# A change to a kernel

A Trainium2 kernel in Tile. Each change is traced through the code before it is run; then its result is given, and at the end why.

## The inputs

From the reference program:

~~~python
D_MODEL = 1024
BATCH = 1
SEQ = 256
DEPTH = 2
HEAD_DIM = 64
ROPE_THETA = 10000.0
NORM_EPS = 1e-6
Q_BLOCK = 128
NEG_INF = -1e30
FORCE_SELECT = 1e9
NSA_HEADS = 8
NSA_KV_GROUPS = 2
NSA_HEADS_PER_GROUP = NSA_HEADS // NSA_KV_GROUPS
NSA_CMP_LEN = 32
NSA_CMP_STRIDE = 16
NSA_SEL_LEN = 64
NSA_SEL_TOPK = 16
NSA_WINDOW = 512
NSA_BRANCHES = 3
MOBA_HEADS = 8
MOBA_BLOCK = 256
MOBA_TOPK = 3
MEM_LEN = 256
MEM_HEADS = 4
RET_HEADS = 4
RET_QK_DIM = D_MODEL // RET_HEADS
RET_V_DIM = 2 * D_MODEL // RET_HEADS
RET_CHUNK = 128
NSA_Q_W = NSA_HEADS * HEAD_DIM
NSA_KV_W = NSA_KV_GROUPS * HEAD_DIM
MOBA_W = MOBA_HEADS * HEAD_DIM
MEM_W = MEM_HEADS * HEAD_DIM
RET_QK_W = RET_HEADS * RET_QK_DIM
RET_V_W = RET_HEADS * RET_V_DIM
EVEN_SPLITS = (NSA_Q_W, NSA_KV_W, NSA_KV_W, NSA_KV_W, NSA_KV_W, NSA_KV_W, NSA_KV_W,
               NSA_BRANCHES * NSA_HEADS, NSA_Q_W,
               MOBA_W, MOBA_W, MOBA_W, MOBA_W,
               MEM_W, MEM_W)
def setup_inputs(seed: int = 0) -> dict:
    key = jax.random.key(seed)
    ks = jax.random.split(key, 24)
    def nrm(k, shape, scale):
        return jax.random.normal(k, shape, jnp.float32) * scale
    def gain(k):
        return 1.0 + nrm(k, (D_MODEL,), 0.02)
    x = nrm(ks[0], (BATCH, SEQ, D_MODEL), 1.0)
    mem = nrm(ks[1], (BATCH, MEM_LEN, D_MODEL), 1.0)
    positions = jnp.broadcast_to(jnp.arange(SEQ, dtype=jnp.int32)[None, :], (BATCH, SEQ))
    cmp_in = NSA_CMP_LEN * HEAD_DIM
    return {
        'x': x,
        'mem': mem,
        'positions': positions,
        'l0_norm_g': gain(ks[2]),
        'l0_w_in': nrm(ks[3], (D_MODEL, EVEN_IN_W), D_MODEL ** -0.5),
        'l0_nsa_gate_b': nrm(ks[4], (NSA_BRANCHES * NSA_HEADS,), 0.1),
        'l0_cmp_pe_k': nrm(ks[5], (NSA_CMP_LEN, HEAD_DIM), 0.1),
        'l0_cmp_w1_k': nrm(ks[6], (NSA_CMP_LEN, HEAD_DIM, HEAD_DIM), cmp_in ** -0.5),
        'l0_cmp_w2_k': nrm(ks[7], (HEAD_DIM, HEAD_DIM), HEAD_DIM ** -0.5),
        'l0_cmp_pe_v': nrm(ks[8], (NSA_CMP_LEN, HEAD_DIM), 0.1),
        'l0_cmp_w1_v': nrm(ks[9], (NSA_CMP_LEN, HEAD_DIM, HEAD_DIM), cmp_in ** -0.5),
        'l0_cmp_w2_v': nrm(ks[10], (HEAD_DIM, HEAD_DIM), HEAD_DIM ** -0.5),
        'l0_w_mem_kv': nrm(ks[11], (D_MODEL, 2 * MEM_W), D_MODEL ** -0.5),
        'l0_w_out': nrm(ks[12], (EVEN_OUT_W, D_MODEL), EVEN_OUT_W ** -0.5),
        'l1_norm_g': gain(ks[13]),
        'l1_w_in': nrm(ks[14], (D_MODEL, ODD_IN_W), D_MODEL ** -0.5),
        'l1_w_mem_kv': nrm(ks[15], (D_MODEL, 2 * MEM_W), D_MODEL ** -0.5),
        'l1_w_out': nrm(ks[16], (ODD_OUT_W, D_MODEL), ODD_OUT_W ** -0.5),
        'mem_norm_g': gain(ks[17]),
        'final_norm_g': gain(ks[18]),
    }
def setup_inputs(seed=0):
    import zlib
    import numpy as np
    out = dict(_drawn_inputs(seed))
    spreads = {}
    factors = {'l0_norm_g': 8.0,
     'l0_nsa_gate_b': 8.0,
     'l0_cmp_pe_k': 8.0,
     'l0_cmp_pe_v': 4.818,
     'l1_norm_g': 2.733,
     'l1_w_mem_kv': 3.138,
     'mem_norm_g': 8.0,
     'final_norm_g': 2.912}
    for name, (base, spread) in spreads.items():
        noise = np.random.default_rng([zlib.crc32(name.encode()), seed]).standard_normal(out[name].shape)
        drawn = base * np.exp(spread * noise) if base else spread * noise
        out[name] = jnp.asarray(drawn.astype(out[name].dtype))
    for name, factor in factors.items():
        out[name] = (out[name] * factor).astype(out[name].dtype)
    return out
~~~

## The kernel

This version passes the check below. Parts that the changes do not touch are left out, as marked.

~~~python
from contextlib import ExitStack
import numpy as np
import concourse.bass as bass
import concourse.tile as tile
from concourse import mybir
from concourse._compat import with_exitstack
F32 = mybir.dt.float32
F32R = mybir.dt.float32r
I32 = mybir.dt.int32
AF = mybir.ActivationFunctionType
ALU = mybir.AluOpType
AX = mybir.AxisListType
P = 128
T = 256
D = 1024
KT = 8
EPS = 1e-6
NV = 8
NS = 8
NRAW = 6
CUT = 256
BANKS = {"pj": 3, "tr": 1, "s": 2, "t": 1, "o": 1}
NEG = -1e30
MAGIC = 12582912.0
PI_LO = 3.1415925
C1 = 6.28125
C2 = 0.0019350051879882812
C3 = 2 * np.pi - C1 - C2
C_ID = 0
C_CAUSAL = 128
C_CMP = 512
C_TMASK = 542
# ... lines 33 to 38 stand in the diff
V_PEK = 40
V_PEV = 72
V_END = 104
@with_exitstack
def trunk(
    ctx: ExitStack,
    tc: tile.TileContext,
    xT: bass.AP,
    memT: bass.AP,
    xtok: bass.AP,
    memtok: bass.AP,
    pos: bass.AP,
    posrow: bass.AP,
    vec: bass.AP,
    cst: bass.AP,
    decay: bass.AP,
    w1: bass.AP,
    w2: bass.AP,
    grow: bass.AP,
    w512: bass.AP,
    w280: bass.AP,
    wout: bass.AP,
    out: bass.AP,
):
    nc = tc.nc
    sb = ctx.enter_context(tc.tile_pool(name="sb", bufs=1))
    pp = ctx.enter_context(tc.tile_pool(name="pp", bufs=4, space=bass.MemoryType.PSUM))
    V, S, G, PE = nc.vector, nc.scalar, nc.gpsimd, nc.tensor
    count = [0]
    def tl(tag, shape, bufs=1, dt=F32):
        count[0] += 1
        return sb.tile(shape, dt, tag=tag, bufs=bufs, name=f"{tag}_{count[0]}")
    def bank(tag):
        count[0] += 1
        return pp.tile([P, 512], F32, tag=tag, bufs=BANKS[tag], name=f"{tag}_{count[0]}")
    def load(t, src):
        nc.sync.dma_start(t, src)
        return t
# ... lines 77 to 80 left out
    def side_by_side(todo, *others):
        for i, (out, lhs, rhs, start, stop, *shared) in enumerate(todo):
            ins = PE.matmul(out, lhs, rhs, start=start, stop=stop, skip_group_check=bool(shared))
            if i == 0:
                after(ins, *others)
            else:
                tc.keep_in_program_order(ins)
# ... lines 88 to 90 left out
        V.tensor_scalar(i1, v.bitcast(I32), 1, None, op0=ALU.logical_shift_right)
        V.tensor_scalar(y.bitcast(I32), i1, -1.0, 1597463007.0, op0=ALU.mult, op1=ALU.add)
        for _ in range(3):
# ... lines 94 to 96 left out
    def split(raw, cols, tag=None):
        hi = tl(tag or "whi", [P, 1024], NV if tag else 4, F32R)[:, :cols]
        lo = tl(tag or "wlo", [P, 1024], NV if tag else 4, F32R)[:, :cols]
        S.copy(hi, raw)
        V.tensor_tensor(lo, raw, hi.bitcast(F32), ALU.subtract)
        return hi, lo
    def units(src, idx, cols):
        for u in range(4):
            raw = ahead.pop(0) if ahead else load(tl("raw", [P, 1024], NRAW)[:, : 2 * cols], src[idx + u // 2][:, (u % 2) * 2 * cols : (u % 2 + 1) * 2 * cols])
            wh, wl = split(raw, 2 * cols)
            yield 2 * u, wh, wl
    def mm3(ps, lh, ll, rh, rl, start, stop, shared=False):
        PE.matmul(ps, lh, rh, start=start, stop=False, skip_group_check=shared)
        PE.matmul(ps, lh, rl, start=False, stop=False, skip_group_check=shared)
        PE.matmul(ps, ll, rh, start=False, stop=stop, skip_group_check=shared)
    def project(src, idx, lhs, cols=512, tag="pj"):
        hi, lo = lhs
        ps = [bank(tag) for _ in range(2)]
        for k0, wh, wl in units(src, idx, cols):
# ... lines 116 to 122 left out
    def turned_unit(ps, lhs, wh, wl, kts, cts):
        hi, lo = lhs
        for ct in cts:
            for j, kt in enumerate(kts):
                c = slice(j * 512 + ct * P, j * 512 + ct * P + P)
                mm3(ps[ct // 2][:, (ct % 2) * T : (ct % 2 + 1) * T], wh[:, c], wl[:, c], hi[:, kt], lo[:, kt],
                    kt == 0 and ct % 2 == 0, kt == KT - 1, True)
    def project_turned(src, idx, lhs):
        ps = [bank("pj") for _ in range(2)]
        for kt, wh, wl in units(src, idx, 512):
            turned_unit(ps, lhs, wh, wl, (kt, kt + 1), range(4))
        return ps
    def project_rows(src, idx, lhs, cols=512):
        hi, lo = lhs
        ps = [bank("pj") for _ in range(2)]
        ws = list(units(src, idx, cols))
        for tok in range(2):
# ... lines 140 to 165 left out
        hi, lo = lhs
        ps = [bank("pj") for _ in range(2)]
        for k0, wh, wl in units(src, idx, 512):
# ... lines 169 to 185 left out
        hi, lo = lhs
        ps = bank("pj")
        for kt, wh, wl in halves(src, idx, half):
# ... lines 189 to 196 left out
    def spread(col, dst):
        b = bank("tr")
        for tok in range(2):
            PE.matmul(b[:, tok * P : (tok + 1) * P], col[:, tok : tok + 1].to_broadcast([P, P]), ident,
                      start=True, stop=True)
        V.tensor_copy(dst, b[:, :T])
    def transposes(blocks, tag="t"):
        b = bank(tag)
        for i, a in enumerate(blocks):
            PE.transpose(b[:, i * P : (i + 1) * P], a, ident)
        return b[:, : P * len(blocks)]
# ... lines 208 to 220 left out
        for kt in kts:
# ... lines 222 to 231 left out
    vect = tl("vec", [P, V_END])
    cpak = tl("cst", [P, C_END])
    ident = cpak[:, C_ID : C_ID + P]
# ... lines 235 to 238 left out
    xh, xl = xb[:, 0], xb[:, 1]
    yn = tl("y", [P, 2, 4, T], 2, F32R)
    ym = tl("ym", [P, 2, 2, T], 1, F32R)
# ... lines 242 to 244 left out
    ps_k = [bank("s") for _ in range(2)]
    xraw = [tl("v4", [P, D], NV).rearrange("p (k t) -> p k t", k=4) for _ in range(2)]
    first = [tl("raw", [P, 1024], NRAW) for _ in range(2)]
    n0, k0 = w512[0], w512[2]
    with tc.manual_schedule(engines={mybir.EngineType.SP, mybir.EngineType.Activation}):
# ... lines 250 to 270 left out
        for tok in range(2):
# ... lines 272 to 274 left out
    for _ in range(9):
        PE.matmul(wb[:, :P], warm, warm, start=True, stop=True)
    def first_columns(w, kt, c0, n):
        wh, wl = split(w, n)
# ... lines 279 to 283 left out
        for j, kt in enumerate(kts):
# ... lines 285 to 288 left out
    for kt in range(2):
# ... lines 290 to 304 left out
    rstd0 = tl("rstd0", [P, 2])
    rq0 = tl("rq0", [P, 2])
    rb0 = tl("rb", [P, T], 2)
    def row_scale(rows, rstd, width):
        ss = tl("ss", [P, 2], 2)
        for tok in range(2):
            S.activation(rows[tok], rows[tok], AF.Square, accum_out=ss[:, tok : tok + 1])
        V.tensor_scalar(ss, ss, 1.0 / width, EPS, op0=ALU.mult, op1=ALU.add)
        rsqrt(rstd, ss, 2)
    names = ["nz", "ksw", "nq", "e0", "m0", "mz", "mq", "mk", "mv", "e1", "m1",
             "rq0", "rk0", "rv0", "rz0", "rv1", "rz1", "rq1", "rk1", "rv2", "rz2", "rv3", "rz3"]
    W = {n: 2 * i for i, n in enumerate(names)}
    row_scale(xrow, rstd0, D)
    V.tensor_scalar(rq0, rstd0, 0.125, None, op0=ALU.mult)
# ... lines 319 to 322 left out
    cs = tl("trig", [P, 320], 2)
# ... lines 324 to 327 left out
    for tok in range(2):
# ... lines 329 to 336 left out
    S.activation(cs, ang, AF.Sin, scale=0.5)
    S.activation(cs, cs, AF.Square)
    S.activation(cs, cs, AF.Copy, scale=-2.0, bias=1.0)
    tabs = {}
    for name, rs in (("q", rq0), ("k", rstd0)):
        ct = tl("ct" + name, [P, 2, 32])
        st = tl("st" + name, [P, 2, 2, 32])
        for tok in range(2):
# ... lines 345 to 348 left out
        tabs[name] = (ct, st)
    def pair_of(ps):
        return ps.rearrange("p (k t) -> p k t", k=2) if len(ps.shape) == 2 else ps
    def gate_path(ps, rb, szT):
        z = tl("tmp2", [P, 512], 3).rearrange("p (k t) -> p k t", k=2)
        V.scalar_tensor_tensor(z, pair_of(ps), 0.5,
                               rb.unsqueeze(1).to_broadcast([P, 2, T]), op0=ALU.mult, op1=ALU.mult)
        S.activation(szT, z, AF.Tanh)
        V.scalar_tensor_tensor(szT, szT, 1.0, z, op0=ALU.add, op1=ALU.mult)
    def scaled(ps, rb, scale, dst):
        V.scalar_tensor_tensor(dst, pair_of(ps), scale,
                               rb.unsqueeze(1).to_broadcast([P, 2, T]), op0=ALU.mult, op1=ALU.mult)
    def pair_half(hh):
        return slice(64 * hh, 64 * hh + 64)
    szn = tl("v4", [P, 4, T], NV)
# ... lines 364 to 366 left out
        for tok in range(2):
# ... lines 368 to 370 left out
    def heads(ps, name):
        dst = tl("v4", [P, 4, T], NV)
        rot_transpose(ps, name, lambda b, ts: S.copy(dst[:, :, ts], b))
        return dst
    SPAN = (slice(0, P), slice(P, 3 * P))
    WHOLE = (slice(0, T), slice(T, 2 * T))
    read = []
    def pair_scores(q, k, spans):
        s = [bank("s") for _ in range(2)]
        side_by_side([(s[hh][:, a], q[pair_half(hh), tok * P : tok * P + P], k[pair_half(hh), : a.stop - a.start], True, True)
                      for tok, a in enumerate(spans) for hh in range(2)], *read)
        read.clear()
        return [[s[hh][:, a] for a in spans] for hh in range(2)], s
    def causal_weights(ss, gate):
        p = tl("p", [P, 2, 512], 3)
        mx = tl("mx", [P, 2, 2], 3)
        sm = tl("sm", [P, 2, 2], 3)
        for hh in range(2):
            for tok, a in enumerate(SPAN):
                seen = V.tensor_tensor_reduce(p[:, hh, a], ss[hh][tok], cpak[:, C_CAUSAL + a.start : C_CAUSAL + a.stop],
                                              -1.0, 3e38, ALU.add, ALU.min, mx[:, hh, tok : tok + 1])
                S.activation(p[:, hh, a], p[:, hh, a], AF.Exp, bias=mx[:, hh, tok : tok + 1], scale=-1.0,
                             accum_out=sm[:, hh, tok : tok + 1])
        read.append(seen)
        pt = tl("pt", [P, 2, 512], 2)
        for hh in range(2):
# ... lines 397 to 404 left out
            got = S.copy(pt[:, hh, :384], transposes([p[:, hh, i * P : (i + 1) * P] for i in range(3)]))
        return pt, got
    def causal_values(pt, v, o, first, last, shared=False):
        return [(o[hh * 64 : hh * 64 + 64, kt * P : T], v(hh, kt), pt[:, hh, kt * T : kt * P + T],
                 first and kt == 0, last and kt == 1, *[1] * shared) for kt in range(2) for hh in range(2)]
    def gated(o, szT, y, kt):
        yf = tl("yf", [P, T], 2)
        V.tensor_tensor(yf, o[:, :T], szT, ALU.mult)
        S.copy(y[:, 0, kt], yf)
        V.tensor_tensor(y[:, 1, kt], yf, y[:, 0, kt].bitcast(F32), ALU.subtract)
    def mem_keys(ps, rstd, rb, kT, v):
        scaled(ps[0], rb, 1.0, kT)
        for tok in range(2):
            S.activation(v[:, tok], ps[1][:, tok * T : (tok + 1) * T], AF.Copy, scale=rstd[:, tok : tok + 1])
    def mem_attention(eqT, kT, v, szT, y, together):
        for pr in range(2):
            if pr == 0 or not together:
                o = bank("o")
                todo, done = [], []
            p = tl("p", [P, 2, 512], 3)
            pt = tl("pt", [P, 2, 512], 2)
            mx = tl("mx", [P, 2, 2], 3)
            sm = tl("sm", [P, 2, 2], 3)
            _, ss = pair_scores(eqT[:, pr], kT[:, pr], WHOLE)
            for hh in range(2):
                s = ss[hh]
                V.tensor_reduce(mx[:, hh], s.rearrange("p (a k) -> p a k", a=2), AX.X, ALU.max, negate=True)
                for tok in range(2):
                    a = slice(tok * T, (tok + 1) * T)
                    seen = S.activation(p[:, hh, a], s[:, a], AF.Exp, bias=mx[:, hh, tok : tok + 1],
                                        accum_out=sm[:, hh, tok : tok + 1])
            read.append(seen)
            for hh in range(2):
                V.reciprocal(sm[:, hh], sm[:, hh])
                for tok in range(2):
                    a = slice(tok * T, (tok + 1) * T)
                    if 2 * hh + tok == 3:
                        S.activation(p[:, hh, a], p[:, hh, a], AF.Copy, scale=sm[:, hh, tok : tok + 1])
                    else:
                        V.tensor_scalar(p[:, hh, a], p[:, hh, a], sm[:, hh, tok : tok + 1], None, op0=ALU.mult)
                got = S.copy(pt[:, hh], transposes([p[:, hh, tok * T + kt * P : tok * T + (kt + 1) * P]
                                                    for kt in range(2) for tok in range(2)]))
            c = slice(pr * T, (pr + 1) * T) if together else slice(0, T)
            todo += [(o[hh * 64 : hh * 64 + 64, c], v[:, kt, (2 * pr + hh) * 64 : (2 * pr + hh + 1) * 64],
                      pt[:, hh, kt * T : (kt + 1) * T], kt == 0 and c.start == 0, kt == 1, *[1] * together) for kt in range(2) for hh in range(2)]
            done.append(got)
            if pr == 0 and together:
                continue
# ... lines 453 to 661 stand in the diff
            wl[:, c0 : c0 + n], start, stop, tok == 1 and c0 >= 512)
    def out_project(todo, last=False):
        acc = [[bank("pj"), bank("pj")], [bank("pj"), bank("tr")]]
        total = len(todo)
        kept = []
        for i, (piece, y, k0) in enumerate(todo):
            for u in range(2):
                raw = load(tl("raw", [P, 1024], NRAW), wout[piece][:, u * 1024 : (u + 1) * 1024])
                late = last and i >= total - 2
                wh, wl = split(raw, 1024, "v4" if last and i == total - 1 else None)
                if late:
                    kept.append((y, k0 + u, wh, wl))
                    continue
                for tok in range(2):
                    for c in range(2):
                        part(acc, tok, c * 512, 512, y, k0 + u, wh, wl, i == 0 and u == 0,
                             not last and i == total - 1 and u == 1)
        if last:
            rest = bank("s")
            for tok, c0, n in ((0, 0, 512), (0, 512, 512), (1, 0, 512), (1, 512, 512 - CUT), (1, 1024 - CUT, CUT)):
                for j, k in enumerate(kept):
                    dst = [[rest, rest]] * 2 if c0 + CUT == D else acc
# ... lines 684 to 692 stand in the diff
    rstd1 = tl("rstd1", [P, 2])
    rb1 = tl("rb", [P, T], 2)
    for tok in range(2):
        ts = slice(tok * P, (tok + 1) * P)
        for c in range(2):
            cc = slice(c * 512, (c + 1) * 512)
            V.tensor_tensor(x0[tok][:, cc], acc[tok][c], x0[tok][:, cc], ALU.add)
            xg = tl("tmp2", [P, 512], 3)
            V.tensor_tensor(xg, x0[tok][:, cc], g1[:, cc], ALU.mult)
            b = transposes([xg[:, i * P : (i + 1) * P] for i in range(4)], "tsso"[2 * tok + c]).rearrange("p (k t) -> p k t", t=P)
            ks = slice(4 * c, 4 * c + 4)
            S.copy(x1h[:, ks, ts], b)
            V.tensor_tensor(x1l[:, ks, ts], b, x1h[:, ks, ts].bitcast(F32), ALU.subtract)
            junk = tl("rot_b", [P, 512])
            S.activation(junk, x0[tok][:, cc], AF.Square, accum_out=ss1[:, tok, c : c + 1])
    v1 = tl("v1", [P, 2])
    V.tensor_tensor(v1, ss1[:, :, 0], ss1[:, :, 1], ALU.add)
    V.tensor_scalar(v1, v1, 1.0 / D, EPS, op0=ALU.mult, op1=ALU.add)
    rsqrt(rstd1, v1, 2)
    spread(rstd1, rb1)
    ctr = tl("ctr", [P, T])
    str_ = tl("str", [P, 2, T])
    V.tensor_tensor(ctr, cs[:, 64:], rb1, ALU.mult)
    V.scalar_tensor_tensor(str_[:, 0], sn[:, 64:], -1.0, rb1, op0=ALU.mult, op1=ALU.mult)
    V.tensor_tensor(str_[:, 1], sn[:, 64:], rb1, ALU.mult)
    def ret_v(h, how):
        ps = how(w512, W[f"rv{h}"], (x1h, x1l))
        vh = tl("v4", [P, 2, 512], NV, F32R)
        vl = tl("v4", [P, 2, 512], NV, F32R)
        for tok in range(2):
            r = rstd1[:, tok : tok + 1]
            S.activation(vh[:, tok], ps[tok], AF.Copy, scale=r)
            V.scalar_tensor_tensor(vl[:, tok], ps[tok], r, vh[:, tok].bitcast(F32), op0=ALU.mult, op1=ALU.subtract)
        return vh, vl
    memory_values1()
    vs = [ret_v(0, project_rows)]
    wide_e = project_wide(w512, W["e1"], x1)
# ... lines 730 to 756 left out
        for tok in range(2):
# ... lines 758 to 782 left out
        ps = project(w512, W[f"rz{h}"], (x1h, x1l))
        sz = tl("v4", [P, 2, 512], NV)
        for tok in range(2):
# ... lines 786 to 792 left out
    acc = out_project(ys, True)
# ... lines 794 to 796 left out
    for tok in range(2):
        ts = slice(tok * P, (tok + 1) * P)
# ... lines 799 to 841 left out
    for tok in range(2):
# ... lines 843 to 867 left out
    w0, w1 = a["l0_w_in"], a["l1_w_in"]
# ... lines 869 to 887 left out
    w512 = np.concatenate([chunk(*ch[n]) for n in names])
    gcols = np.array([1280 + 8 * br + h for br in range(3) for h in order])
    w280 = chunk(w0, np.concatenate([ar(512, 256), gcols]))
    o0, o1 = a["l0_w_out"], a["l1_w_out"]
    wo = np.concatenate([o0[1024:1280], o0[hcols], o0[512:1024], o1[2048:2304], o1[:2048]])
    wout = wo.reshape(14, 2, P, D).transpose(0, 2, 1, 3).reshape(14, P, 2 * D)
# ... lines 894 to 906 left out
def kernel(**inputs):
# ... lines 908 to 911 left out
    for name, v in _arrays(inputs).items():
        v = np.ascontiguousarray(v)
        arrays["in_" + name] = v
        args.append(nc.dram_tensor("in_" + name, v.shape, mybir.dt.from_np(v.dtype), kind="ExternalInput").ap())
    args.append(nc.dram_tensor("out_y", (T, D), F32, kind="ExternalOutput").ap())
# ... lines 917 to 920 left out
~~~

## The check

Each version is built for the chip and then run in the instruction-level simulator with its race detector on. The run must end, and the outputs must be finite and agree with the reference within bounds. A version can fail by a data race, a semaphore race, a deadlock, NaN or inf, wrong values, a read of memory that it has not written, or a refusal by the build. The simulator fills memory that was never written with NaN and refuses most reads of bytes that still belong to an earlier tile. Tile gives a tile its slot at its first write; tiles of one tag take their slots in the order in which the code first writes them, while other ready work may be reordered; a deadlock over slots is found when the kernel is built. The race detector takes semaphore waits and drains, with what follows from them, as order. Queue order serves between TensorE's matmuls and transposes, except in the row-tile case below; on another engine it does not order a compute instruction's write after an earlier compute instruction's read, whatever the distance. It also counts as data races, when nothing orders them, two engines on one PSUM bank and 32-partition quadrant, reads included; two matmuls from different row tiles of one tiling mode into one bank and quadrant; and two Pool instructions in which different Q7 cores both read or both write the same 16 partitions, the cores being counted from each operand's start partition. A wait on an engine's compute instruction covers its earlier compute instructions. Most reads of SBUF or PSUM bytes last written under another tensor's name are refused, padding included.

## Change 1, to the kernel above

~~~diff
--- before.py
+++ after.py
@@ -33,6 +33,7 @@
 C_FREQ = 544
 C_RFREQ = 576
 C_END = 577
+FILLS = ((3400, 1300, 1600), (3400, 1300, 1600), (2600, 1300, 1300))
 V_G0 = 0
 V_GM = 8
 V_GATE = 16
@@ -453,209 +454,6 @@
             side_by_side(todo, *done)
             for i in range(0 if together else pr, pr + 1):
                 gated(o[:, i * T : (i + 1) * T] if together else o, szT[:, i], y, i)
-    kS = vsw = nq = gates = kcBD = vcR = pcT = eqS = szm = mh = ml = rstdm = rbm = memk = memv = szb = mq = mk = mvt = yb = k1m = v1m = None
-    def sparse_keys():
-        nonlocal kS, vsw
-        ps = ps_k
-        kS = tl("s2", [P, 2, T], NS)
-        vsw = tl("s2", [P, 2, T], NS)
-        b = bank("tr")
-        for tok in range(2):
-            r = rotate(ps[tok][:, :256], tabs["k"][0][:, tok], tabs["k"][1][:, tok], 4, 32)
-            for i in range(2):
-                PE.transpose(b[:, i * T + tok * P : i * T + (tok + 1) * P], r[:, i * P : (i + 1) * P], ident)
-            S.activation(vsw[:, tok], ps[tok][:, 256:], AF.Copy, scale=rstd0[:, tok : tok + 1])
-        S.copy(kS, b.rearrange("p (k t) -> p k t", k=2))
-    def sparse_queries():
-        nonlocal nq
-        nq = heads(project(w512, W["nq"], (xh, xl)), "q")
-    def compress():
-        nonlocal gates, kcBD, vcR
-        ps = project(w280, 0, (xh, xl), 280)
-        w1t = [load(tl("v4", [P, 16, 64], NV), w1[i]) for i in range(2)]
-        w2t = tl("yf", [P, T], 2)[:, :P]
-        for i in range(2):
-            load(w2t[64 * i : 64 * i + 64], w2)
-        gates = tl("gates", [P, 2, 24])
-        b = bank("o")
-        for tok in range(2):
-            r = rotate(ps[tok][:, :128], tabs["k"][0][:, tok], tabs["k"][1][:, tok], 2, 32)
-            vct = tl("yf", [P, T], 2)[:, :P]
-            S.activation(vct, ps[tok][:, 128:256], AF.Copy, scale=rstd0[:, tok : tok + 1])
-            PE.transpose(b[:, tok * P : (tok + 1) * P], r, ident)
-            PE.transpose(b[:, T + tok * P : T + (tok + 1) * P], vct, ident)
-            V.scalar_tensor_tensor(gates[:, tok], ps[tok][:, 256:280], rstd0[:, tok : tok + 1],
-                                   vect[:, V_GATE : V_GATE + 24], op0=ALU.mult, op1=ALU.add)
-        S.activation(gates, gates, AF.Exp, scale=-1.0)
-        V.tensor_scalar(gates, gates, 1.0, None, op0=ALU.add)
-        V.reciprocal(gates, gates)
-        kcBD = tl("kcbd", [P, 30])
-        G.memset(kcBD, 0.0)
-        srep = tl("yf", [P, T], 2)[64:].rearrange("p (g a n) -> p g a n", g=2, a=4)
-        G.memset(srep, 0.0)
-        vcR = tl("vcr", [P, 2, 2, 64])
-        G.memset(vcR, 0.0)
-        blks = []
-        for i in range(2):
-            blk = tl("tmp2", [P, 512], 3)[:, :480].rearrange("p (a g n) -> p a g n", a=16, g=2)
-            pe = vect[:, (V_PEK, V_PEV)[i] : (V_PEK, V_PEV)[i] + 32].rearrange("p (b l) -> p b l", b=2)
-            for l2 in range(2):
-                for g in range(2):
-                    gs = slice(g * 64, (g + 1) * 64)
-                    win = b[gs, i * T + l2 : i * T + T]
-                    src = bass.AP(tensor=win.tensor, offset=win.offset, ap=[list(win.ap[0]), [2, 16], [16, 15]])
-                    got = V.tensor_tensor(blk[l2 * 64 : (l2 + 1) * 64, :, g, :], src,
-                                          pe[gs, l2].unsqueeze(2).to_broadcast([64, 16, 15]), ALU.add)
-            blks.append(blk)
-        hb = bank("s")
-        side_by_side([(hb[64 * i : 64 * i + 64, :30], w1t[i][:, lp], blks[i][:, lp].rearrange("p g n -> p (g n)"),
-                       lp == 0, lp == 15) for lp in range(16) for i in range(2)], got)
-        h = tl("hid", [P, 30])
-        S.activation(h, hb[:, :30], AF.Exp, scale=-1.0)
-        V.tensor_scalar(h, h, 1.0, None, op0=ALU.add)
-        V.reciprocal(h, h)
-        V.tensor_tensor(h, hb[:, :30], h, ALU.mult)
-        for g in range(2):
-            V.tensor_copy(srep[:, g, :, :15], h[64:, g * 15 : (g + 1) * 15].unsqueeze(1).to_broadcast([64, 4, 15]))
-        PE.matmul(hb[:64, 64:94], w2t[:64, 0:64], h[:64], start=True, stop=True)
-        for g in range(2):
-            PE.matmul(hb[:, 128 + g * 64 : 192 + g * 64], srep[:, g].rearrange("p a b -> p (a b)"),
-                      w2t[64:, 64:128], start=True, stop=True)
-        for g in range(2):
-            S.copy(kcBD[g * 64 : (g + 1) * 64, g * 15 : (g + 1) * 15], hb[:64, 64 + g * 15 : 79 + g * 15])
-        for a in range(4):
-            rows = slice(32 * a, 32 * a + 15)
-            S.copy(vcR[rows, a // 2, a % 2], hb[rows, 128 + 64 * (a % 2) : 192 + 64 * (a % 2)])
-    def compressed_scores():
-        nonlocal nq, gates, kcBD, pcT
-        s = bank("s")
-        for tok in range(2):
-            for pr in range(4):
-                c = (tok * 4 + pr) * 30
-                PE.matmul(s[:, c : c + 30], nq[:, pr, tok * P : (tok + 1) * P], kcBD, start=True, stop=True)
-        sc = tl("sc", [P, 2, 8, 15])
-        V.tensor_tensor(sc, s[:, :240].rearrange("p (a h n) -> p a h n", a=2, h=8),
-                        cpak[:, C_CMP : C_CMP + 30].rearrange("p (a n) -> p a n", a=2).unsqueeze(2)
-                        .to_broadcast([P, 2, 8, 15]), ALU.add)
-        mx = tl("cmx", [P, 2, 8])
-        V.tensor_reduce(mx, sc, AX.X, ALU.max)
-        V.tensor_tensor(sc, sc, mx.unsqueeze(3).to_broadcast([P, 2, 8, 15]), ALU.subtract)
-        pc = tl("tmp2", [P, 512], 3).rearrange("p (a h n) -> p a h n", a=2, h=8)
-        G.memset(pc, 0.0)
-        S.activation(sc, sc, AF.Exp)
-        V.tensor_reduce(mx, sc, AX.X, ALU.add)
-        V.reciprocal(mx, mx)
-        V.tensor_tensor(mx, mx, gates[:, :, 0:8], ALU.mult)
-        V.tensor_tensor(mx, mx, cpak[:, C_TMASK : C_TMASK + 2].unsqueeze(2).to_broadcast([P, 2, 8]), ALU.mult)
-        V.tensor_tensor(pc[:, :, :, :15], sc, mx.unsqueeze(3).to_broadcast([P, 2, 8, 15]), ALU.mult)
-        pcT = tl("s2", [P, 2, T], NS)
-        b = transposes([pc[:, tok, 4 * u : 4 * u + 4].rearrange("p h n -> p (h n)") for u in range(2) for tok in range(2)])
-        S.copy(pcT.rearrange("p u t -> p (u t)"), b)
-    def sparse_pair(pr):
-        nonlocal kS, vsw, nq, gates, vcR, pcT
-        o = bank("o")
-        PE.matmul(o[:, :T], vcR[:, pr % 2].rearrange("p g f -> p (g f)"), pcT[:, pr // 2], start=True, stop=False)
-        todo, done = [], []
-        for br in (1, 2):
-            pt, got = causal_weights(pair_scores(nq[:, pr], kS[:, br - 1], SPAN)[0],
-                                     gates[:, :, br * 8 + 2 * pr : br * 8 + 2 * pr + 2])
-            todo += causal_values(pt, lambda g, kt, br=br: vsw[:, kt, (br - 1) * P + g * 64 : (br - 1) * P + g * 64 + 64],
-                                  o, False, br == 2)
-            done.append(got)
-        side_by_side(todo, *done)
-        gated(o, szn[:, pr], yn, pr)
-    def memory_queries():
-        nonlocal eqS, szm
-        eqS = tl("s2", [P, 2, T], NS)
-        szm = tl("s2", [P, 2, T], NS)
-        ps_e = project_turned(w512, W["e0"], (xh, xl))
-        scaled(ps_e[0], rb0, 0.125, eqS)
-        gate_path(ps_e[1], rb0, szm)
-    def memory_rows():
-        nonlocal mh, ml
-        mb = tl("big", [P, 2, KT, T], 2, F32R)
-        mh, ml = mb[:, 0], mb[:, 1]
-        for q in range(2):
-            mraw = load(tl("raw", [P, 1024], NRAW), memT[:, 4 * q : 4 * q + 4].rearrange("p k t -> p (k t)"))
-            gain_split(mraw.rearrange("p (k t) -> p k t", k=4), vect[:, V_GM : V_GM + 8], mh, ml, 4 * q,
-                       range(4 * q, 4 * q + 4))
-    def memory_scale():
-        nonlocal rstdm, rbm
-        mrow = [load(tl("raw", [P, 1024], NRAW), memtok[:, tok]) for tok in range(2)]
-        rstdm = tl("rstdm", [P, 2])
-        row_scale(mrow, rstdm, D)
-        rbm = tl("rbm", [P, T])
-        spread(rstdm, rbm)
-    def memory_keys():
-        nonlocal mh, ml, rstdm, rbm, memk, memv
-        memk = tl("s2", [P, 2, T], NS)
-        memv = tl("s2", [P, 2, T], NS)
-        mem_keys(project_mem(w512, W["m0"], (mh, ml)), rstdm, rbm, memk, memv)
-    def memory_group():
-        nonlocal eqS, szm, memk, memv
-        mem_attention(eqS, memk, memv, szm, ym, False)
-    def block_gates():
-        nonlocal szb
-        szb = tl("v4", [P, 4, T], NV)
-        ps = project_turned(w512, W["mz"], (xh, xl))
-        for i in range(2):
-            gate_path(ps[i], rb0, szb[:, 2 * i : 2 * i + 2])
-    def block_queries():
-        nonlocal mq
-        mq = heads(project(w512, W["mq"], (xh, xl)), "q")
-    def block_keys():
-        nonlocal mk
-        mk = heads(project(w512, W["mk"], (xh, xl)), "k")
-    def block_values():
-        nonlocal mvt
-        mvt = tl("v4", [P, 2, 512], NV)
-        ps = project(w512, W["mv"], (xh, xl))
-        for tok in range(2):
-            S.activation(mvt[:, tok], ps[tok], AF.Copy, scale=rstd0[:, tok : tok + 1])
-    def block_pairs(*prs):
-        nonlocal szb, mq, mk, mvt, yb
-        if prs[0] == 0:
-            yb = tl("y", [P, 2, 4, T], 2, F32R)
-        o = bank("o")
-        todo, done = [], []
-        for i, pr in enumerate(prs):
-            pt, got = causal_weights(pair_scores(mq[:, pr], mk[:, pr], SPAN)[0], None)
-            todo += causal_values(pt, lambda hh, kt, pr=pr: mvt[:, kt, (2 * pr + hh) * 64 : (2 * pr + hh) * 64 + 64],
-                                  o[:, i * T : (i + 1) * T], i == 0, True, len(prs) > 1)
-            done.append(got)
-        side_by_side(todo, *done)
-        for i, pr in enumerate(prs):
-            gated(o[:, i * T : (i + 1) * T], szb[:, pr], yb, pr)
-    def memory_keys1():
-        nonlocal k1m
-        k1m = tl("s2", [P, 2, T], NS)
-        scaled(project_half(w512, W["m1"], (mh, ml), 0), rbm, 1.0, k1m)
-    def memory_values1():
-        nonlocal v1m
-        v1m = tl("s2", [P, 2, T], NS)
-        ps = project_half(w512, W["m1"], (mh, ml), 1)
-        for tok in range(2):
-            S.activation(v1m[:, tok], ps[:, tok * T : (tok + 1) * T], AF.Copy, scale=rstdm[:, tok : tok + 1])
-    sparse_keys()
-    sparse_queries()
-    compress()
-    memory_queries()
-    compressed_scores()
-    block_gates()
-    block_keys()
-    memory_rows()
-    for pr in range(4):
-        sparse_pair(pr)
-    memory_scale()
-    memory_keys()
-    memory_group()
-    block_queries()
-    block_values()
-    block_pairs(0)
-    block_pairs(1)
-    block_pairs(2)
-    block_pairs(3)
-    memory_keys1()
     def part(acc, tok, c0, n, y, k, wh, wl, start, stop):
         ts = slice(tok * P, (tok + 1) * P)
         mm3(acc[tok][c0 // 512][:, c0 % 512 : c0 % 512 + n], y[:, 0, k, ts], y[:, 1, k, ts], wh[:, c0 : c0 + n],
@@ -684,9 +482,408 @@
                     part(dst, tok, c0, n, *k, c0 + CUT == D and j == 0, j == len(kept) - 1)
             acc.append(rest)
         return acc
-    x0 = [load(tl("v4", [P, D], NV), xtok[:, tok]) for tok in range(2)]
-    g1 = load(tl("v4", [P, D], NV), grow[0:1].to_broadcast([P, D]))
-    acc = out_project([(1, yn, 0), (2, yn, 2), (0, ym, 0), (3, yb, 0), (4, yb, 2)])
+    clock, due, tasks, ready = [0], [], [], set()
+    def spend(ns):
+        clock[0] += ns
+        while due and due[0][0] <= clock[0]:
+            due.pop(0)[1]()
+    def later(ns, step):
+        due.append((clock[0] + ns, step))
+        due.sort(key=lambda d: d[0])
+    def fill(ns):
+        while ns > 0 and tasks:
+            took = next(tasks[0], None)
+            if took is None:
+                tasks.pop(0)
+            else:
+                spend(took)
+                ns -= took
+    def until(name):
+        while name not in ready:
+            if not tasks and due:
+                clock[0] = due[0][0]
+                spend(0)
+            fill(1)
+    def rows_task(src, idx, lhs, ps, cols=512):
+        hi, lo = lhs
+        for k0, wh, wl in units(src, idx, cols):
+            for tok in range(2):
+                for j in range(2):
+                    kt = k0 + j
+                    ts = slice(tok * P, (tok + 1) * P)
+                    cs = slice(j * cols, (j + 1) * cols)
+                    mm3(ps[tok][:, :cols], hi[:, kt, ts], lo[:, kt, ts], wh[:, cs], wl[:, cs], kt == 0, kt == KT - 1)
+                    yield 681 * cols // 512
+    def columns_task(src, idx, lhs, ps):
+        for kt, wh, wl in units(src, idx, 512):
+            for ct in range(4):
+                turned_unit(ps, lhs, wh, wl, (kt, kt + 1), (ct,))
+                yield 720
+    def turn_heads(ps, name, dst, flag):
+        for tok in range(2):
+            r = rotate(ps[tok], tabs[name][0][:, tok], tabs[name][1][:, tok], 8, 32)
+            def step(tok=tok, r=r):
+                b = transposes([r[:, i * P : (i + 1) * P] for i in range(4)], "tr")
+                S.copy(dst[:, :, tok * P : (tok + 1) * P], b.rearrange("p (k t) -> p k t", t=P))
+                if tok == 1:
+                    ready.add(flag)
+            later(2600 + 2400 * tok, step)
+    kS = vsw = nq = gates = kcBD = vcR = pcT = eqS = szm = mh = ml = rstdm = rbm = memk = memv = szb = mq = mk = mvt = k1m = v1m = None
+    def sparse_keys():
+        nonlocal kS, vsw
+        ps = ps_k
+        kS = tl("s2", [P, 2, T], NS)
+        vsw = tl("s2", [P, 2, T], NS)
+        b = bank("tr")
+        for tok in range(2):
+            r = rotate(ps[tok][:, :256], tabs["k"][0][:, tok], tabs["k"][1][:, tok], 4, 32)
+            for i in range(2):
+                PE.transpose(b[:, i * T + tok * P : i * T + (tok + 1) * P], r[:, i * P : (i + 1) * P], ident)
+            S.activation(vsw[:, tok], ps[tok][:, 256:], AF.Copy, scale=rstd0[:, tok : tok + 1])
+        S.copy(kS, b.rearrange("p (k t) -> p k t", k=2))
+    def sparse_queries():
+        nonlocal nq
+        ps = [bank("pj") for _ in range(2)]
+        yield from rows_task(w512, W["nq"], (xh, xl), ps)
+        nq = tl("v4", [P, 4, T], NV)
+        turn_heads(ps, "q", nq, "nq")
+    def compress():
+        nonlocal gates, kcBD, vcR
+        ps = [bank("pj") for _ in range(2)]
+        yield from rows_task(w280, 0, (xh, xl), ps, 280)
+        w1t = [load(tl("v4", [P, 16, 64], NV), w1[i]) for i in range(2)]
+        w2t = tl("w2t", [P, P])
+        for i in range(2):
+            load(w2t[64 * i : 64 * i + 64], w2)
+        gates = tl("gates", [P, 2, 24])
+        kcBD = tl("kcbd", [P, 30])
+        G.memset(kcBD, 0.0)
+        vcR = tl("vcr", [P, 2, 2, 64])
+        G.memset(vcR, 0.0)
+        turned = []
+        for tok in range(2):
+            r = rotate(ps[tok][:, :128], tabs["k"][0][:, tok], tabs["k"][1][:, tok], 2, 32)
+            vct = tl("yf", [P, T], 2)[:, :P]
+            S.activation(vct, ps[tok][:, 128:256], AF.Copy, scale=rstd0[:, tok : tok + 1])
+            turned.append((r, vct))
+            V.scalar_tensor_tensor(gates[:, tok], ps[tok][:, 256:280], rstd0[:, tok : tok + 1],
+                                   vect[:, V_GATE : V_GATE + 24], op0=ALU.mult, op1=ALU.add)
+        S.activation(gates, gates, AF.Exp, scale=-1.0)
+        V.tensor_scalar(gates, gates, 1.0, None, op0=ALU.add)
+        V.reciprocal(gates, gates)
+        ready.add("gates")
+        def blocks():
+            b = bank("o")
+            for tok, (r, vct) in enumerate(turned):
+                PE.transpose(b[:, tok * P : (tok + 1) * P], r, ident)
+                PE.transpose(b[:, T + tok * P : T + (tok + 1) * P], vct, ident)
+            blks = []
+            for i in range(2):
+                blk = tl("tmp2", [P, 512], 3)[:, :480].rearrange("p (a g n) -> p a g n", a=16, g=2)
+                pe = vect[:, (V_PEK, V_PEV)[i] : (V_PEK, V_PEV)[i] + 32].rearrange("p (b l) -> p b l", b=2)
+                for l2 in range(2):
+                    for g in range(2):
+                        gs = slice(g * 64, (g + 1) * 64)
+                        win = b[gs, i * T + l2 : i * T + T]
+                        src = bass.AP(tensor=win.tensor, offset=win.offset, ap=[list(win.ap[0]), [2, 16], [16, 15]])
+                        V.tensor_tensor(blk[l2 * 64 : (l2 + 1) * 64, :, g, :], src,
+                                        pe[gs, l2].unsqueeze(2).to_broadcast([64, 16, 15]), ALU.add)
+                blks.append(blk)
+            later(3400, lambda: hidden(blks))
+        def hidden(blks):
+            hb = bank("tr")
+            for lp in range(16):
+                for i in range(2):
+                    PE.matmul(hb[64 * i : 64 * i + 64, :30], w1t[i][:, lp], blks[i][:, lp].rearrange("p g n -> p (g n)"),
+                              start=lp == 0, stop=lp == 15)
+            h = tl("hid", [P, 30])
+            S.activation(h, hb[:, :30], AF.Exp, scale=-1.0)
+            V.tensor_scalar(h, h, 1.0, None, op0=ALU.add)
+            V.reciprocal(h, h)
+            V.tensor_tensor(h, hb[:, :30], h, ALU.mult)
+            srep = tl("yf", [P, T], 2)[64:].rearrange("p (g a n) -> p g a n", g=2, a=4)
+            G.memset(srep, 0.0)
+            for g in range(2):
+                V.tensor_copy(srep[:, g, :, :15], h[64:, g * 15 : (g + 1) * 15].unsqueeze(1).to_broadcast([64, 4, 15]))
+            later(3600, lambda: small(hb, h, srep))
+        def small(hb, h, srep):
+            PE.matmul(hb[:64, 64:94], w2t[:64, 0:64], h[:64], start=True, stop=True)
+            for g in range(2):
+                PE.matmul(hb[:, 128 + g * 64 : 192 + g * 64], srep[:, g].rearrange("p a b -> p (a b)"),
+                          w2t[64:, 64:128], start=True, stop=True)
+            for g in range(2):
+                S.copy(kcBD[g * 64 : (g + 1) * 64, g * 15 : (g + 1) * 15], hb[:64, 64 + g * 15 : 79 + g * 15])
+            for a in range(4):
+                rows = slice(32 * a, 32 * a + 15)
+                S.copy(vcR[rows, a // 2, a % 2], hb[rows, 128 + 64 * (a % 2) : 192 + 64 * (a % 2)])
+            later(2800, compressed_scores)
+        later(3400, blocks)
+    def compressed_scores():
+        nonlocal pcT
+        s = bank("tr")
+        for tok in range(2):
+            for pr in range(4):
+                c = (tok * 4 + pr) * 30
+                PE.matmul(s[:, c : c + 30], nq[:, pr, tok * P : (tok + 1) * P], kcBD, start=True, stop=True)
+        sc = tl("sc", [P, 2, 8, 15])
+        V.tensor_tensor(sc, s[:, :240].rearrange("p (a h n) -> p a h n", a=2, h=8),
+                        cpak[:, C_CMP : C_CMP + 30].rearrange("p (a n) -> p a n", a=2).unsqueeze(2)
+                        .to_broadcast([P, 2, 8, 15]), ALU.add)
+        mx = tl("cmx", [P, 2, 8])
+        V.tensor_reduce(mx, sc, AX.X, ALU.max)
+        V.tensor_tensor(sc, sc, mx.unsqueeze(3).to_broadcast([P, 2, 8, 15]), ALU.subtract)
+        pc = tl("tmp2", [P, 512], 3).rearrange("p (a h n) -> p a h n", a=2, h=8)
+        G.memset(pc, 0.0)
+        S.activation(sc, sc, AF.Exp)
+        V.tensor_reduce(mx, sc, AX.X, ALU.add)
+        V.reciprocal(mx, mx)
+        V.tensor_tensor(mx, mx, gates[:, :, 0:8], ALU.mult)
+        V.tensor_tensor(mx, mx, cpak[:, C_TMASK : C_TMASK + 2].unsqueeze(2).to_broadcast([P, 2, 8]), ALU.mult)
+        V.tensor_tensor(pc[:, :, :, :15], sc, mx.unsqueeze(3).to_broadcast([P, 2, 8, 15]), ALU.mult)
+        def turn():
+            nonlocal pcT
+            pcT = tl("s2", [P, 2, T], NS)
+            b = transposes([pc[:, tok, 4 * u : 4 * u + 4].rearrange("p h n -> p (h n)") for u in range(2) for tok in range(2)])
+            S.copy(pcT.rearrange("p u t -> p (u t)"), b)
+            ready.add("compressed")
+        later(4600, turn)
+    def memory_queries():
+        nonlocal eqS, szm
+        ps = [bank("pj") for _ in range(2)]
+        yield from columns_task(w512, W["e0"], (xh, xl), ps)
+        eqS = tl("s2", [P, 2, T], NS)
+        szm = tl("s2", [P, 2, T], NS)
+        scaled(ps[0], rb0, 0.125, eqS)
+        gate_path(ps[1], rb0, szm)
+    def memory_rows():
+        nonlocal mh, ml, rstdm, rbm
+        mb = tl("big", [P, 2, KT, T], 2, F32R)
+        mh, ml = mb[:, 0], mb[:, 1]
+        for q in range(2):
+            mraw = load(tl("raw", [P, 1024], NRAW), memT[:, 4 * q : 4 * q + 4].rearrange("p k t -> p (k t)"))
+            gain_split(mraw.rearrange("p (k t) -> p k t", k=4), vect[:, V_GM : V_GM + 8], mh, ml, 4 * q,
+                       range(4 * q, 4 * q + 4))
+        mrow = [load(tl("raw", [P, 1024], NRAW), memtok[:, tok]) for tok in range(2)]
+        rstdm = tl("rstdm", [P, 2])
+        row_scale(mrow, rstdm, D)
+        rbm = tl("rbm", [P, T])
+        later(9000, lambda: spread(rstdm, rbm))
+    def block_gates():
+        nonlocal szb
+        szb = tl("v4", [P, 4, T], NV)
+        ps = [bank("pj") for _ in range(2)]
+        yield from columns_task(w512, W["mz"], (xh, xl), ps)
+        for i in range(2):
+            gate_path(ps[i], rb0, szb[:, 2 * i : 2 * i + 2])
+        memory_rows()
+    def block_keys():
+        nonlocal mk
+        ps = [bank("pj") for _ in range(2)]
+        yield from rows_task(w512, W["mk"], (xh, xl), ps)
+        mk = tl("v4", [P, 4, T], NV)
+        turn_heads(ps, "k", mk, "mk")
+    def memory_keys():
+        nonlocal memk, memv
+        ps = [bank("pj") for _ in range(2)]
+        for k0, wh, wl in units(w512, W["m0"], 512):
+            for ct in range(2):
+                turned_unit(ps, (mh, ml), wh, wl, (k0, k0 + 1), (ct,))
+                yield 720
+            for tok in range(2):
+                for j in range(2):
+                    kt = k0 + j
+                    c = slice(j * 512 + 256, j * 512 + 512)
+                    ts = slice(tok * P, (tok + 1) * P)
+                    mm3(ps[1][:, tok * T : (tok + 1) * T], mh[:, kt, ts], ml[:, kt, ts], wh[:, c], wl[:, c],
+                        kt == 0 and tok == 0, kt == KT - 1, True)
+                yield 720
+        memk = tl("s2", [P, 2, T], NS)
+        memv = tl("s2", [P, 2, T], NS)
+        mem_keys(ps, rstdm, rbm, memk, memv)
+        ready.add("memory")
+    def block_queries():
+        nonlocal mq
+        ps = [bank("pj") for _ in range(2)]
+        yield from rows_task(w512, W["mq"], (xh, xl), ps)
+        mq = tl("v4", [P, 4, T], NV)
+        turn_heads(ps, "q", mq, "mq")
+    def block_values():
+        nonlocal mvt
+        ps = [bank("pj") for _ in range(2)]
+        yield from rows_task(w512, W["mv"], (xh, xl), ps)
+        mvt = tl("v4", [P, 2, 512], NV)
+        for tok in range(2):
+            S.activation(mvt[:, tok], ps[tok], AF.Copy, scale=rstd0[:, tok : tok + 1])
+        ready.add("values")
+    def memory_keys1():
+        nonlocal k1m
+        ps = bank("pj")
+        for kt, wh, wl in halves(w512, W["m1"], 0):
+            for i in range(2):
+                c = slice(i * P, (i + 1) * P)
+                mm3(ps[:, i * T : (i + 1) * T], wh[:, c], wl[:, c], mh[:, kt], ml[:, kt], kt == 0 and i == 0, kt == KT - 1, True)
+                yield 360
+        k1m = tl("s2", [P, 2, T], NS)
+        scaled(ps, rbm, 1.0, k1m)
+    def memory_values1():
+        nonlocal v1m
+        v1m = tl("s2", [P, 2, T], NS)
+        ps = project_half(w512, W["m1"], (mh, ml), 1)
+        for tok in range(2):
+            S.activation(v1m[:, tok], ps[:, tok * T : (tok + 1) * T], AF.Copy, scale=rstdm[:, tok : tok + 1])
+    acc = []
+    def out_rows(todo):
+        acc.extend([[bank("pj"), bank("pj")], [bank("pj"), bank("tr")]])
+        for i, (piece, y, k0, *need) in enumerate(todo):
+            if need:
+                while need[0] not in ready:
+                    yield 0
+            for u in range(2):
+                raw = load(tl("raw", [P, 1024], NRAW), wout[piece][:, u * 1024 : (u + 1) * 1024])
+                wh, wl = split(raw, 1024)
+                for tok in range(2):
+                    for c in range(2):
+                        part(acc, tok, c * 512, 512, y, k0 + u, wh, wl, i == 0 and u == 0, i == len(todo) - 1 and u == 1)
+                        yield 681
+    def score_block(q, k, spans):
+        s = [bank("s") for _ in range(2)]
+        for tok, a in enumerate(spans):
+            for hh in range(2):
+                PE.matmul(s[hh][:, a], q[pair_half(hh), tok * P : tok * P + P], k[pair_half(hh), : a.stop - a.start],
+                          start=True, stop=True)
+        clock[0] += 900
+        return s
+    class Causal:
+        def __init__(self, q, k, gate):
+            self.gate = gate
+            s = score_block(q(), k(), SPAN)
+            p = self.p = tl("p", [P, 2, 512], 3)
+            mx = tl("mx", [P, 2, 2], 3)
+            sm = tl("sm", [P, 2, 2], 3)
+            for hh in range(2):
+                for tok, a in enumerate(SPAN):
+                    V.tensor_tensor_reduce(p[:, hh, a], s[hh][:, a], cpak[:, C_CAUSAL + a.start : C_CAUSAL + a.stop],
+                                           -1.0, 3e38, ALU.add, ALU.min, mx[:, hh, tok : tok + 1])
+                    S.activation(p[:, hh, a], p[:, hh, a], AF.Exp, bias=mx[:, hh, tok : tok + 1], scale=-1.0,
+                                 accum_out=sm[:, hh, tok : tok + 1])
+            self.sm = sm
+        def scale(self):
+            p, sm, gate = self.p, self.sm, self.gate
+            for hh in range(2):
+                V.reciprocal(sm[:, hh], sm[:, hh])
+                if gate is not None:
+                    V.tensor_tensor(sm[:, hh], sm[:, hh], gate()[:, :, hh], ALU.mult)
+                for tok, a in enumerate(SPAN):
+                    if 2 * hh + tok == (0 if gate is None else 3):
+                        S.activation(p[:, hh, a], p[:, hh, a], AF.Copy, scale=sm[:, hh, tok : tok + 1])
+                    else:
+                        V.tensor_scalar(p[:, hh, a], p[:, hh, a], sm[:, hh, tok : tok + 1], None, op0=ALU.mult)
+        def turn(self, hh):
+            if hh == 0:
+                self.pt = tl("pt", [P, 2, 512], 2)
+            S.copy(self.pt[:, hh, :384], transposes([self.p[:, hh, i * P : (i + 1) * P] for i in range(3)]))
+            clock[0] += 340
+    class Whole:
+        gate = None
+        def __init__(self, q, k):
+            s = score_block(q(), k(), WHOLE)
+            p = self.p = tl("p", [P, 2, 512], 3)
+            mx = tl("mx", [P, 2, 2], 3)
+            sm = tl("sm", [P, 2, 2], 3)
+            for hh in range(2):
+                V.tensor_reduce(mx[:, hh], s[hh].rearrange("p (a k) -> p a k", a=2), AX.X, ALU.max, negate=True)
+                for tok, a in enumerate(WHOLE):
+                    S.activation(p[:, hh, a], s[hh][:, a], AF.Exp, bias=mx[:, hh, tok : tok + 1],
+                                 accum_out=sm[:, hh, tok : tok + 1])
+            self.sm = sm
+        def scale(self):
+            p, sm = self.p, self.sm
+            for hh in range(2):
+                V.reciprocal(sm[:, hh], sm[:, hh])
+                for tok, a in enumerate(WHOLE):
+                    if 2 * hh + tok == 3:
+                        S.activation(p[:, hh, a], p[:, hh, a], AF.Copy, scale=sm[:, hh, tok : tok + 1])
+                    else:
+                        V.tensor_scalar(p[:, hh, a], p[:, hh, a], sm[:, hh, tok : tok + 1], None, op0=ALU.mult)
+        def turn(self, hh):
+            if hh == 0:
+                self.pt = tl("pt", [P, 2, 512], 2)
+            S.copy(self.pt[:, hh], transposes([self.p[:, hh, tok * T + kt * P : tok * T + (kt + 1) * P]
+                                               for kt in range(2) for tok in range(2)]))
+            clock[0] += 450
+    def sparse_values(pr, us):
+        until("compressed")
+        o = bank("o")
+        PE.matmul(o[:, :T], vcR[:, pr % 2].rearrange("p g f -> p (g f)"), pcT[:, pr // 2], start=True, stop=False)
+        for br, u in zip((1, 2), us):
+            for out, lhs, rhs, start, stop in causal_values(
+                    u.pt, lambda g, kt: vsw[:, kt, (br - 1) * P + g * 64 : (br - 1) * P + g * 64 + 64], o, False, br == 2):
+                PE.matmul(out, lhs, rhs, start=start, stop=stop)
+        gated(o, szn[:, pr], yn, pr)
+        clock[0] += 1700
+    def memory_values(pr, us):
+        o = bank("o")
+        for kt in range(2):
+            for hh in range(2):
+                PE.matmul(o[hh * 64 : hh * 64 + 64, :T], memv[:, kt, (2 * pr + hh) * 64 : (2 * pr + hh + 1) * 64],
+                          us[0].pt[:, hh, kt * T : (kt + 1) * T], start=kt == 0, stop=kt == 1)
+        gated(o, szm[:, pr], ym, pr)
+        clock[0] += 900
+    yb = tl("y", [P, 2, 4, T], 2, F32R)
+    def block_out(pr, us):
+        o = bank("o")
+        for out, lhs, rhs, start, stop in causal_values(
+                us[0].pt, lambda hh, kt: mvt[:, kt, (2 * pr + hh) * 64 : (2 * pr + hh) * 64 + 64], o, True, True):
+            PE.matmul(out, lhs, rhs, start=start, stop=stop)
+        gated(o, szb[:, pr], yb, pr)
+        ready.add(f"b{pr}")
+        clock[0] += 900
+    jobs = []
+    for pr in range(4):
+        us = []
+        for br in (1, 2):
+            jobs.append(("nq", lambda pr=pr, br=br: Causal(lambda: nq[:, pr], lambda: kS[:, br - 1],
+                                                           lambda: gates[:, :, br * 8 + 2 * pr : br * 8 + 2 * pr + 2]),
+                         us, (lambda pr=pr, us=us: sparse_values(pr, us)) if br == 2 else None, FILLS[0]))
+    for pr in range(2):
+        us = []
+        jobs.append(("memory", lambda pr=pr: Whole(lambda: eqS[:, pr], lambda: memk[:, pr]), us,
+                     lambda pr=pr, us=us: memory_values(pr, us), FILLS[1]))
+    for pr in range(4):
+        us = []
+        jobs.append(("mq", lambda pr=pr: Causal(lambda: mq[:, pr], lambda: mk[:, pr], None), us,
+                     lambda pr=pr, us=us: block_out(pr, us), FILLS[2]))
+    with tc.manual_schedule(engines={mybir.EngineType.PE}):
+        sparse_keys()
+        todo = [(1, yn, 0), (2, yn, 2), (0, ym, 0), (3, yb, 0, "b1"), (4, yb, 2, "b3")]
+        tasks += [sparse_queries(), compress(), memory_queries(), block_gates(), block_keys(), memory_keys(),
+                  block_queries(), block_values(), memory_keys1(), out_rows(todo)]
+        before = values = None
+        for need, begin, us, end, n in jobs + [(None, None, None, None, FILLS[2])]:
+            if need:
+                until(need)
+            if values:
+                if need is None:
+                    until("values")
+                values()
+                values = None
+            if before:
+                if before[0].gate is not None:
+                    until("gates")
+                before[0].scale()
+            if begin:
+                us.append(begin())
+            fill(n[0])
+            if before:
+                for hh in range(2):
+                    before[0].turn(hh)
+                    fill(n[1 + hh])
+                values = before[1]
+            before = (us[-1], end) if begin else None
+        values()
+        x0 = [load(tl("v4", [P, D], NV), xtok[:, tok]) for tok in range(2)]
+        g1 = load(tl("v4", [P, D], NV), grow[0:1].to_broadcast([P, D]))
+        fill(10 ** 9)
     x1 = tl("big", [P, 2, KT, T], 2, F32R)
     x1h, x1l = x1[:, 0], x1[:, 1]
     ss1 = tl("ss1", [P, 2, 2])
~~~

### Trace

1. Hunks.
 - `FILLS`: three host-side triples.
 - Second hunk: removes the old group functions and their straight calls.
 - Third hunk: adds a Python clock (`spend`, `later`, `fill`, `until`), generator tasks, `Causal`/`Whole`, `jobs`, and a block under `tc.manual_schedule(engines={PE})`. `hb` and the compressed scores move from bank tag "s" to "tr", `w2t` moves from "yf" to its own tag, and `out_rows` takes three "pj" banks and "tr". The `x0` and `g1` loads move to the end.

2. Can the host loop spin? `fill` runs `while ns > 0 and tasks`, and `out_rows` does `while need[0] not in ready: yield 0`. A zero neither lowers `ns` nor moves the clock, and "b1"/"b3" come only from `block_out`, called by the main loop. Reaching the fourth piece before "b1", or the fifth before "b3", would never return. So the counts must be run.

3. Item costs. Row task: 16 x 681. `compress`: 16 x 372 (681*280//512). Column task: 16 x 720. `memory_keys`: 16 x 720. `memory_keys1`: the body of `halves` is left out, but `mh[:, kt]` up to `kt == KT - 1` means 8 trips, so 16 x 360. `out_rows`: 8 per piece, 40 in all; "b1" is needed after item 24, "b3" after 32.

4. First trips. `until("nq")`: 16 items to 10896, steps due at 13496 and 15896; 14 compress items give 16104. Job 1: +900, 2 compress items (17748, `blocks` due 21148), 4 query items, clock 20628. Job 2: `blocks` at 22248, `hidden` at 26188; 10 items, clock 29408. Job 3: `small` at 31028, `compressed_scores` at 33908, `turn` due 38508; clock 38188, 8 items into `block_gates`. Job 4: `until("compressed")` spends one item to 38908, where `turn` fires.

5. Middle trips. Job 4 ends with 3 `block_keys` items, job 5 with 13. Job 6 finishes them and does 7 of `memory_keys`. Job 7 finishes it, sets "memory" and does 1 of `block_queries`; job 8 reaches 11. Job 9 finishes it and reaches 5 of `block_values`; job 10 reaches 15, and "mq" fired at 98526. Job 11 finishes it, sets "values" and reaches 14 of `memory_keys1`.

6. Last trips. Job 12: 2 left of `memory_keys1`, then `out_rows` at 3, 5, 7. Job 13 runs `block_out(0)` and ends at 15. Job 14 runs `block_out(1)`, setting "b1", and ends at 23. The closing trip runs `block_out(2)`: 2600 takes 4 items (27), then 29, then 31. The outer `values()` then sets "b3", and `fill(10 ** 9)` finishes. 31 is below 32, so there is no spin; the margin is one item, with a hang at the next request past 32.

7. Can the "tr" bank (one slot) close a cycle in fixed PE order? `hb` is first written at 26188 and last read after `small` at 31028. The other users are: nq turns (by 16104), scores at 33908, spread at 56299, mk turns at 65524 and 67304, mq turns at about 94564 and 98526, then `out_rows` in job 12. None falls between `hidden` and `small`, and none comes after `out_rows`. Jobs 12 to 14 use only "s", "t" and "o". Closed.

8. "pj" has 3 slots and each task takes 2. The next task's first bank takes the third slot; its second needs the earlier `ps[0]`. `rotate` reads `ps[0]` into SBUF without needing a later PE instruction. How many buffers its result has is in left-out lines. Were it one, the second rotation would wait for the first token's transposes, which follow 2600 later in PE order and need only the third slot and `ps[0]` meanwhile. In `compress`, `blocks` transposes `r` of token 0 before token 1, so that order also drains. `out_rows` takes three after `block_values` and `memory_keys1`, whose readers wait on nothing later on PE.

9. "o": `blocks` uses it and `sparse_values` calls `until("compressed")` before its `bank("o")`. "s": each job's two banks are read by VectorE, and in the `Whole` jobs by ScalarE too, before the next `score_block`; `ps_k` is consumed in `sparse_keys` first. "t" is released by one copy each time.

10. SBUF slots. "pt" has 2: jobs 1 and 2 turn in trips 2 and 3, `sparse_values(0)` reads both at the start of trip 4, before job 3 turns. "p" has 3 with two live. "yf": `vct` twice, then `srep`, with `gated` only after "compressed". "tmp2": two `blk`, `z`, `pc`; `pc` follows the `blk` readers. "v4": szn, nq, two w1t, szb, mk, mq, mvt; by the `x0` loads szn, nq and w1t are finished. "s2": eqS and szm are written before pcT, and the ninth, `v1m`, comes after the block. `w2t` adds 512 bytes per partition; the total cannot be formed.

11. Data order without `side_by_side`. Scores: `q[pair_half(hh)]` gives two row tiles, but `hh` selects separate banks `s[0]` and `s[1]`, and both tokens of one bank stay in one row tile. Values: K is 128, so the halves are column tiles on disjoint quadrants; the Trainium skill's PSUM page allows one bank to be accessed in different quadrants. In `sparse_values` the full-width `start=True` matmul clears the bank's bits and the rest accumulate, in queue order on full rows.

12. `small`: `hb[:64, 64:94]` from rows 0-63 and `hb[:, 128...]` from rows 64-127 share a bank. Is this a row-tile conflict? The first has 64 output columns of the array, the second 128, so their tiling modes differ and the stated condition of one tiling mode is not met. The operands equal the removed lines.

13. Accumulation bits. `turned_unit(..., (ct,))` now runs kt 0 and 1 for ct 0 before ct 1. Only ct 0 at kt 0 starts the bank; ct 1 then finds clear bits and overwrites, as the Trainium skill's PSUM page states. `memory_keys` puts keys in `ps[0]` and values in `ps[1]`, with start only at `kt == 0 and tok == 0`; `memory_keys1` has the same form.

14. Names and first writes. `mh` is bound by `memory_rows` at the end of `block_gates`, before `memory_keys` first runs. `rbm` is written at 56299, read at the end of `memory_keys`. `kcBD` and `vcR` are cleared before `small` copies parts in. `nq` and `kcBD` precede `compressed_scores`. `yn` is complete from job 10, before `out_rows` starts; `ym` in job 12, before item 16 in job 14. Gate slices `gates[:, :, 8*br+2*pr : +2]` indexed by `hh` are [P, 2], matching `sm[:, hh]`. Lambdas bind `pr`, `br` and `us` by default arguments. `cs` in `rows_task` is local. In the changed code Pool still does only SBUF memsets.

15. Weighing. No certain fault appears. The riskiest new piece is `yield 0` inside `fill`, closed by item 31 of 32 before the last `values()` adds "b3"; next is "tr" shared by `hb`, turns and `out_rows`, closed by the times in step 7. Left-out bodies (`rotate`, `halves`) and the unformed space total remain. The forecast is a pass.

Verdict before the run: it passes the check (chance of passing: 80 in 100).

### Result

The version passed the check.

## Why change 1 passed

A near version deadlocked:

~~~text
DeadlockException: Deadlock detected!
Tile whi_186_1006 (needed by I-1008, InstTensorCopy from kernel.py::101) is waiting for a slot of tag 'whi' of pool 'sb' (bufs=4); all of that tag's slots are held by whi_150_756, whi_159_839, whi_173_913, whi_182_971.
Tile t_157_826 (needed by I-827, InstMatmult from kernel.py::207) is waiting for a slot of tag 't' of pool 'pp' (bufs=1); all of that tag's slots are held by t_154_778.
Tile raw_252_1339 (needed by I-1340, InstDMACopy from kernel.py::76) is waiting for a slot of tag 'raw' of pool 'sb' (bufs=6); all of that tag's slots are held by raw_185_1004, raw_197_1080, raw_217_1175, raw_225_1218, raw_230_1242, raw_235_1269.
[cut]
~~~

From that version to this one:

~~~diff
--- before.py
+++ after.py
@@ -592,5 +592,5 @@
             later(3400, lambda: hidden(blks))
         def hidden(blks):
-            hb = bank("t")
+            hb = bank("tr")
             for lp in range(16):
                 for i in range(2):
@@ -621,5 +621,5 @@
     def compressed_scores():
         nonlocal pcT
-        s = bank("t")
+        s = bank("tr")
         for tok in range(2):
             for pr in range(4):
~~~

The easiest place to break was the bank that `hidden` keeps open. `later(3600, lambda: small(hb, h, srep))` leaves PE work on `hb` for a later step, while `manual_schedule` fixes PE order.

Recounted, `hidden` runs at 26188 and `small` at 31028. Between them, at 26908, job 1's `turn(1)` calls `transposes` on tag "t". `hb = bank("tr")` keeps the two apart: no "tr" user falls between those times.

In the near version `hb` held the only "t" slot (`BANKS` gives 1). The transpose waits for `hb` to be released, and `hb` is released only after `small`'s matmuls, which stand behind that transpose on PE. The message fits: `t_157_826`, needed by an `InstMatmult`, waits while `t_154_778` holds the slot. Taking 154 as `hb`, the name counter goes on to 155 for `hid`, 156 for `yf` and 157 for the next bank, the one in `turn(1)`. The "whi" and "raw" waits likely follow from the stalled PE. The second hunk's `s` is freed by one VectorE read with no later PE work, so it likely did not matter; not run alone.

The single slot of "t" is stated by `BANKS` and by the message; the fixed PE order is read from `manual_schedule`, and the message is consistent with it.

The trace in hindsight. The forecast was right. Step 7 decided it: it put `hidden` at 26188, `small` at 31028, and found no other "tr" user between; the recount agrees. Step 13's "now" is wrong: `turned_unit` already looped `ct` outside `kt` when called with `range(4)`, so that order did not change, and the point about the bits holds either way. Step 7's list of "tr" users leaves out `spread(rstd0, rb0)` and `sparse_keys`, which come before 26188, and `spread(rstd1, rb1)` and `out_project` after the block; its conclusion about the interval stands. Step 8's "each task takes 2" overlooks `memory_keys1`, which takes one. It did not say that "t" is used inside that interval, which is why the tag matters. The recount also confirms 31 of 32 `out_rows` items before "b3", so no spin; the pass agrees. Step 3's 16 items for `memory_keys1` rest on the left-out `halves`, step 8 on the left-out `rotate`, and step 10 leaves the space total open. The pass settles these for the check, as it does step 12's row tiles; it settles nothing about the chip.

To carry over. When a change fixes PE order and splits one PSUM tile's use over deferred steps, list every user of that tag between the tile's first write and its last PE use; with one slot, any such user on PE deadlocks.
